# A change to a kernel

A Trainium2 kernel in raw Bass for eight cores. Each change is traced through the code before it is run; then its result is given, and at the end why.

## The inputs

From the reference program:

~~~python
D_MODEL = 1024
BATCH = 1
SEQ = 2048
DEPTH = 1
N_MEM = 256
GLA_HEADS = 4
GLA_DK = D_MODEL // 16
GLA_DV = D_MODEL // 8
GLA_RANK = 16
GLA_GATE_NORM = 16.0
GLA_CHUNK = 64
SB_HEADS = 4
SB_DH = D_MODEL // 16
SB_BLOCK = 128
SB_GROUPS = 8
MEM_HEADS = 4
MEM_DH = D_MODEL // 16
GLA_QK_W = GLA_HEADS * GLA_DK
GLA_V_W = GLA_HEADS * GLA_DV
SB_W = SB_HEADS * SB_DH
MEM_W = MEM_HEADS * MEM_DH
D_MIX = GLA_V_W + SB_W + MEM_W
SPLIT_NAMES = ("gla_q", "gla_k", "gla_v", "gla_gate", "gla_alpha",
               "sb_q", "sb_k", "sb_v", "sb_gate", "mem_q", "mem_gate")
SPLIT_SIZES = (GLA_QK_W, GLA_QK_W, GLA_V_W, GLA_V_W, GLA_RANK,
               SB_W, SB_W, SB_W, SB_W, MEM_W, MEM_W)
D_IN = 3088
ALPHA = (2.0 * DEPTH) ** 0.25
BETA = (8.0 * DEPTH) ** -0.25
LN_EPS = 1e-5
RMS_EPS = 1e-6
kernel_name = "gla_stickbreaking_memxattn_deepnorm_hybrid"
_drawn_inputs = setup_inputs
def setup_inputs(seed: int = 0) -> dict:
    key = jax.random.key(seed)
    ks = jax.random.split(key, 10)
    x = jax.random.normal(ks[0], (BATCH, SEQ, D_MODEL), jnp.float32)
    mem = jax.random.normal(ks[1], (BATCH, N_MEM, D_MODEL), jnp.float32)
    col_scale = np.full((D_IN,), D_MODEL ** -0.5, np.float32)
    off = 0
    for name, n in zip(SPLIT_NAMES, SPLIT_SIZES):
        if name in ("gla_v", "sb_v"):
            col_scale[off:off + n] *= BETA
        off += n
    w_in = jax.random.normal(ks[2], (DEPTH, D_MODEL, D_IN), jnp.float32) * jnp.asarray(col_scale)
    w_alpha2 = jax.random.normal(ks[3], (DEPTH, GLA_RANK, GLA_QK_W), jnp.float32) * GLA_RANK ** -0.5
    b_alpha = 0.1 * jax.random.normal(ks[4], (DEPTH, GLA_QK_W), jnp.float32)
    gla_norm_w = 1.0 + 0.02 * jax.random.normal(ks[5], (DEPTH, GLA_DV), jnp.float32)
    mkv_scale = np.concatenate([np.full((MEM_W,), D_MODEL ** -0.5, np.float32),
                                np.full((MEM_W,), D_MODEL ** -0.5 * BETA, np.float32)])
    w_mem_kv = jax.random.normal(ks[6], (DEPTH, D_MODEL, 2 * MEM_W), jnp.float32) * jnp.asarray(mkv_scale)
    w_out = jax.random.normal(ks[7], (DEPTH, D_MIX, D_MODEL), jnp.float32) * (D_MIX ** -0.5 * BETA)
    ln_g = 1.0 + 0.02 * jax.random.normal(ks[8], (DEPTH, D_MODEL), jnp.float32)
    ln_b = 0.02 * jax.random.normal(ks[9], (DEPTH, D_MODEL), jnp.float32)
    return {"x": x, "mem": mem, "w_in": w_in, "w_alpha2": w_alpha2, "b_alpha": b_alpha,
            "gla_norm_w": gla_norm_w, "w_mem_kv": w_mem_kv, "w_out": w_out,
            "ln_g": ln_g, "ln_b": ln_b}
def setup_inputs(seed=0):
    import zlib
    import numpy as np
    out = dict(_drawn_inputs(seed))
    spreads = {}
    factors = {'mem': 6.657,
     'b_alpha': 6.255,
     'gla_norm_w': 43.02,
     'w_mem_kv': 5.744,
     'ln_g': 8.984,
     'ln_b': 8.555}
    for name, (base, spread) in spreads.items():
        noise = np.random.default_rng([zlib.crc32(name.encode()), seed]).standard_normal(out[name].shape)
        drawn = base * np.exp(spread * noise) if base else spread * noise
        out[name] = __import__('jax').numpy.asarray(drawn.astype(out[name].dtype))
    for name, factor in factors.items():
        out[name] = (out[name] * factor).astype(out[name].dtype)
    return out
~~~

## The kernel

This version passes the check below. Parts that the changes do not touch are left out, as marked.

~~~python
import concourse.bass as bass
from concourse import mybir
from concourse.alu_op_type import AluOpType as ALU
from contextlib import ExitStack
F32 = mybir.dt.float32
F32R = mybir.dt.float32r
I32 = mybir.dt.int32
AX = mybir.AxisListType
ACT = mybir.ActivationFunctionType
CORES = 8
P = 128
T = 2048
D = 1024
KC = D // P
OWN = T // CORES
TILES = OWN // P
NPAIR = T // OWN
NPRE = NPAIR - 1
BANK = 512
N_MEM = 256
GLA_H, DK, DV, RANK = 4, 64, 128, 16
# ... lines 22 to 24 left out
W = PAIRS * P
MB = N_MEM // P
HW = SB_H * DH
SCALE = DH ** -0.5
GATE_NORM = 16.0
ALPHA = 2.0 ** 0.25
LN_EPS, RMS_EPS = 1e-5, 1e-6
# ... lines 32 to 40 left out
XQ = 4
GATE_COLS = [GG, GG + 2 * P, SG, MG]
X_OWN = 2
HALF, LO_ROW, BIAS_ROW = P // 2, 2 * RANK, 3 * RANK
STACK = HALF + BIAS_ROW + 1
W_EARLY = (GLA_H, GLA_H + 1)
# ... lines 47 to 50 left out
def three_passes(hi, lo, x_hi, x_lo):
    return ((hi, x_hi), (hi, x_lo), (lo, x_hi))
def project_own(nc, ins, ident, later, x_hi, x_lo, x_raw, wk, wvka, q_both, gate, gv, qs, att, kd, end_decay, mem_out, o_sb, state, scratch, units_ps, k_ps, block, sems):
    UNITS = ["gk", "ga", "gq", "mq", "sq", "gv0", "km", "vm", "sv", "sk"]
    ITEMS = ["gk0", "gk1", "gk2", "gk3", "ga", "gq0", "gq1", "mq", "sq", "gv0", "mem", "km", "vm", "wvka0", "wvka1", "wk", "next"]
    PIECES = {"gk": XQ, "gq": 2}
    MEM = 0
# ... lines 58 to 68 left out
    NB = 2
    with ExitStack() as ctx:
        sb = lambda n, s, d=F32: ctx.enter_context(nc.sbuf_tensor(n, s, d))
# ... lines 72 to 95 left out
        bank = ctx.enter_context(nc.psum_tensor("own_bank", [P, 5, BANK], F32))
# ... lines 97 to 129 left out
        def places(name):
            at = place[name]
# ... lines 132 to 169 left out
        def head_rows(h):
            return slice(h % 2 * DK, h % 2 * DK + DK)
# ... lines 172 to 189 left out
        def _(pool):
            nc.gpsimd.memset(places("ga")[0][:, 0:KC * P].bitcast(F32), 0.0).then_inc(pads_set, 1)
            pool.wait_ge(pads_set, 1)
            for pad in mq_pad:
                for half in range(2):
                    rows = slice((1 - half) * DH, (2 - half) * DH)
# ... lines 196 to 218 left out
        def _(act):
            load_table(nc, EXP_LN_SET)
            def round_item(name):
# ... lines 222 to 234 left out
                nc.scalar.activation(hi, raw, ACT.Copy).then_inc(rounded, 1)
            def take(name):
                act.wait_ge(acc_ready, unit_at[name] + 1)
                acc = of_unit(name)
                if name in TAKEN_BY_ACT:
                    if name == "vm":
                        last = nc.scalar.activation(vm, acc, ACT.Copy)
                    elif name == "gv0":
                        last = nc.scalar.activation(gv[:, :, 0:2 * P], acc, ACT.Copy)
                    else:
                        for a in range(2):
                            last = nc.scalar.activation(qk[:, :, W + a * P:W + (a + 1) * P],
                                                        acc[:, a, :].rearrange("p (s t) -> p s t", t=P), ACT.Copy)
                    last.then_inc(evacuated_act, 1)
                    return
                if name == "km":
                    last = nc.scalar.activation(km[0], acc, ACT.Copy)
                else:
                    to = q_both if name == "sq" else mq_pad[0]
                    for half in range(2):
                        rows = slice(half * DH, (half + 1) * DH)
                        last = nc.scalar.activation(to[rows, half::2, :], acc[rows], ACT.Copy)
                last.then_inc(act_taken, 1)
            def softplus():
# ... lines 259 to 262 left out
                nc.scalar.activation(view, view, ACT.Exp, scale=-1.0).then_inc(soft_exp, 1)
                act.wait_ge(soft_exp, 1)
                nc.scalar.activation(view, view, ACT.Ln, bias=1.0).then_inc(log_done, 1)
            def take_g(s):
                act.wait_ge(summed, PAIRS * (s + 1))
                nc.scalar.activation(fac[:, s, FROM_START, :].rearrange("p (a t) -> p a t", t=P),
                                     gsum[:, :, s * P:(s + 1) * P], ACT.Copy, scale=1.0 / GATE_NORM).then_inc(g_copied, 1)
            def factors(s):
# ... lines 271 to 273 left out
                nc.scalar.activation(fac[:, s], fac[:, s], ACT.Exp, scale=-1.0).then_inc(fac_done, 1)
            def exps(s):
                act.wait_ge(top_done, s + 1)
                for h in range(MEM_H):
                    scores = wide_ps[:, h // 2, h % 2 * N_MEM:(h % 2 + 1) * N_MEM]
                    last = nc.scalar.activation(probs[:, s, h, :], scores, ACT.Exp, bias=top[:, s, h:h + 1], scale=SCALE,
                                                accum_out=total[:, s, h:h + 1])
                last.then_inc(exp_done, 1)
            def copy_probs(s):
# ... lines 283 to 285 left out
                nc.scalar.activation(probsT[:, :, :].rearrange("p (b j) t -> p b j t", b=2),
                                     wide_ps.rearrange("p b (j t) -> p b j t", t=P), ACT.Copy
                                     ).then_inc(pt_done, 1)
            def spread_queries(s, b):
# ... lines 290 to 294 left out
                for l, c in list(enumerate(LEVELS))[2 * b:2 * b + 2]:
                    for half in range(2):
                        rows = slice(half * DK, (half + 1) * DK)
                        last = nc.scalar.activation(
                            spread[rows, l, :, half, :].rearrange("p a (b r) -> p a b r", r=c),
                            fac[rows, s, l, :].rearrange("p (a b u r) -> p a b u r", a=PAIRS, u=2, r=c)[:, :, :, 1, :], ACT.Copy)
                last.then_inc(spread_done, 1)
            for q in range(XQ):
                act.wait_ge(x_loaded[q], 16)
                (hi,), raw = x_quarter(q, x_hi)
                nc.scalar.activation(hi, raw, ACT.Copy).then_inc(x_rounded, 1)
# ... lines 306 to 338 left out
            nc.scalar.activation(kd[:, :], kd_ps, ACT.Copy).then_inc(natural, 1)
# ... lines 340 to 347 left out
        def _(dve):
# ... lines 349 to 352 left out
            def take(name):
# ... lines 354 to 358 left out
                if name in ("sq", "mq"):
                    hi, lo = (q_both, q_both) if name == "sq" else mq_pad
                    for half in range(2):
                        rows = slice(half * DH, (half + 1) * DH)
                        to = slice((1 - half) * DH, (2 - half) * DH) if name == "sq" else rows
# ... lines 364 to 374 left out
            def maxima(s):
# ... lines 376 to 379 left out
                nc.vector.tensor_scalar(top[:, s, :], top[:, s, :], -SCALE, None, ALU.mult).then_inc(top_done, 1)
            def take_memory(s):
# ... lines 382 to 385 left out
                nc.vector.tensor_tensor(mem_out[:, s, :].rearrange("p (h d) -> p h d", d=DH),
                                        mo_ps[:, s, :].rearrange("p (h d) -> p h d", d=DH),
                                        inverse[:, s, :].rearrange("p (h a) -> p h a", a=1).to_broadcast([P, MEM_H, DH]),
                                        ALU.mult).then_inc(mo_read, 1)
# ... lines 390 to 392 left out
            def multiply(s):
                dve.wait_ge(fac_done, s + 1)
                dve.wait_ge(*taken("gq"))
                for l, c in enumerate(LEVELS):
                    view = blocks(fac[:, s, l, :], c)
                    nc.vector.tensor_tensor(view, roles(s, c), view, ALU.mult)
                if s == 0:
                    nc.vector.tensor_tensor(fac[:, s, TO_END, :], qk[:, s, 0:W], fac[:, s, TO_END, :], ALU.mult)
                    nc.vector.tensor_copy(end_decay[:, :], fac[:, s, FROM_START, :].rearrange(
                        "p (a t) -> p a t", t=P)[:, :, P - 1:P].rearrange("p a b -> p (a b)"))
                nc.vector.tensor_tensor(qs[:, s, :], qk[:, s, W:2 * W], fac[:, s, FROM_START, :], ALU.mult).then_inc(m_done, 1)
            def overlay(s, first, end):
# ... lines 405 to 407 left out
                for l in range(first, end):
# ... lines 409 to 411 left out
                    if l == NL:
                        ins_ = nc.vector.copy_predicated(
                            att[:, s], ident[:, :].bitcast(I32).rearrange("p (h t) -> p h t", h=1).to_broadcast([P, GLA_H, P]),
                            kq_ps[:, s * GLA_H:(s + 1) * GLA_H].rearrange("p (h a) -> p h a", a=1).to_broadcast([P, GLA_H, P]))
                    else:
                        c, shape = LEVELS[l], "p (h b r) -> p h b r"
                        ins_ = nc.vector.copy_predicated(
                            att[:, s].rearrange("p h (b u r) -> p h b u r", u=2, r=c)[:, :, :, 1, :],
                            level_mask[:, l, :].bitcast(I32).rearrange(shape, h=1, r=c).to_broadcast([P, GLA_H, P // (2 * c), c]),
                            lev_ps(l // 2)[:, (l % 2) * W:(l % 2 + 1) * W].rearrange(shape, h=GLA_H, r=c))
# ... lines 422 to 438 left out
            for a in range(PAIRS):
                last = nc.vector.tensor_scalar(logit[:, a, :], logit_ps[:, a * OWN:(a + 1) * OWN], b2[:, a:a + 1], None, ALU.add)
# ... lines 441 to 447 left out
            for s in range(TILES):
                for a in range(PAIRS):
                    cols = slice(s * P, (s + 1) * P)
                    nc.vector.tensor_tensor_scan(gsum[:, a, cols], unit[:, :], soft[:, a, cols], 0.0, ALU.mult, ALU.add
# ... lines 452 to 469 left out
            nc.vector.tensor_tensor(same_token, qk[:, :, 0:W], qk[:, :, W:2 * W], ALU.mult).then_inc(same_done, 1)
# ... lines 471 to 478 left out
        def _(pe):
            def run(name, *between):
# ... lines 481 to 490 left out
                acc, at = units_ps[u % NB], MEM if name in ("km", "vm") else X_OWN
# ... lines 492 to 495 left out
                if name == "ga":
                    w = whi[:, 0:KC * P].rearrange("p (k c) -> p k c", c=P)
                    for k in range(KC):
                        for x in (x_hi, x_lo):
                            last = nc.tensor.matmul(acc[:, 0:OWN], w[:, k, :], x[:, at, k, :],
                                                    start=(k == 0 and x is x_hi), stop=(k == KC - 1 and x is x_lo))
                elif name == "gk":
                    for q in range(XQ):
                        pe.wait_ge(x_split, q + 1)
                        pe.wait_ge(*split_done(f"gk{q}"))
                        for a, n in ((a, n) for a in range(2) for n in range(KC // XQ)):
                            k, at_ = q * KC // XQ + n, (q * 2 + a) * KC // XQ + n
                            ws = (w[:, at_ * P:(at_ + 1) * P] for w in (whi, wlo))
                            for i, (w, x) in enumerate(three_passes(*ws, x_hi[:, at, k], x_lo[:, at, k])):
                                last = nc.tensor.matmul(acc[:, a * OWN:(a + 1) * OWN], w, x, start=(k == 0 and a == 0 and i == 0),
                                                        stop=(k == KC - 1 and a == 1 and i == 2), skip_group_check=True)
                elif name in ("vm", "gv0", "sv"):
                    for i in range(2):
                        for k in range(KC):
# ... lines 515 to 519 left out
                            for n, (w, x) in enumerate(three_passes(*ws, x_hi[:, at, k], x_lo[:, at, k])):
                                last = nc.tensor.matmul(acc[:, i * 2 * P:(i + 1) * 2 * P], x[:, i * P:(i + 1) * P], w,
                                                        start=(k == 0 and n == 0), stop=(k == KC - 1 and n == 2))
                else:
                    for a in range(2):
                        if a and name == "gq":
                            pe.wait_ge(*split_done("gq1"))
                        for k in range(KC):
                            work_before(a, k)
                            ws = (w[:, (a * KC + k) * P:(a * KC + k + 1) * P] for w in (whi, wlo))
                            for n, (w, x) in enumerate(three_passes(*ws, x_hi[:, at, k], x_lo[:, at, k])):
# ... lines 531 to 540 left out
            def scores(s):
# ... lines 542 to 544 left out
                for h in range(MEM_H):
                    out_ = wide_ps[:, h // 2, h % 2 * N_MEM:(h % 2 + 1) * N_MEM]
                    q = [m[:, h, s * P:(s + 1) * P] for m in mq_pad]
                    for n, (a, b) in enumerate(three_passes(*q, km[0][:, h // 2, :], km[1][:, h // 2, :])):
# ... lines 549 to 566 left out
            def level_bank(s, b):
# ... lines 568 to 571 left out
                for l in range(2 * b, min(2 * b + 2, NL)):
                    for a in range(PAIRS):
                        at = (l % 2) * W + a * P
                        last = nc.tensor.matmul(lev_ps(b)[:, at:at + P], fac[:, s, l, a * P:(a + 1) * P],
                                                spread[:, l, a, :, :].rearrange("p h r -> p (h r)"), start=True, stop=True)
                last.then_inc(lev_ready, 1)
            def keys_queries():
                pe.wait_ge(same_done, 1)
                for s in range(TILES):
                    for a in range(PAIRS):
                        at = s * GLA_H + 2 * a
                        last = nc.tensor.matmul(kq_ps[:, at:at + 2], same_token[:, s, a * P:(a + 1) * P], of_half[:, :],
# ... lines 584 to 609 left out
def stick_prefix(nc, ins, x_hi, x_lo, x_raw, wk, wvka, q_both, v_ps, kt_ps, ident, k_all, ga_all, o_sb, gate, w2_raw, w2, low_0, low_t, k_ps, block, sems, own):
# ... lines 611 to 616 left out
    OUT_STEPS = slice(0, 2), slice(2, 4)
    GATE_STEPS = [(LAST - 1, 0), (LAST - 1, 2), (LAST, 0), (LAST, 1), (LAST, 2)]
    with ExitStack() as ctx:
        sb = lambda n, s, d=F32: ctx.enter_context(nc.sbuf_tensor(n, s, d))
# ... lines 621 to 653 left out
        HEAD_ROWS = [(slice(half * DH, (half + 1) * DH), slice(half, None, 2)) for half in range(2)]
        QUARTERS = SB_H
        def turned(n):
            return [(i, i * P) for i in range(2)] if n < SB_H else [(slice(0, 2), 0)]
# ... lines 658 to 666 left out
        def quarter(j, h):
            ks = slice(h * KC // QUARTERS, (h + 1) * KC // QUARTERS)
# ... lines 669 to 680 left out
        def low_columns(b):
            cols = slice((b - 1) * BANK, min(b * BANK, NPRE * OWN - BANK))
            return cols, k_ps[0:RANK, 0:cols.stop - cols.start]
# ... lines 684 to 713 left out
        def _(pool):
# ... lines 715 to 729 left out
            for b in range(1, KC // 2):
# ... lines 731 to 733 left out
                cols, _ = low_columns(b)
                nc.gpsimd.tensor_copy(low_t[HALF:HALF + RANK, cols], low_t[0:RANK, cols].bitcast(F32)).then_inc(low_copied, 1)
            pool.wait_ge(low_copied, KC // 2 - 1)
        @block.scalar
        def _(act):
            def round_x(j, h):
# ... lines 740 to 743 left out
                nc.scalar.activation(hi, raw, ACT.Copy).then_inc(x_rounded, 1)
            def sigmoids(n):
# ... lines 746 to 752 left out
                nc.scalar.activation(beta[:, s], z, ACT.Sigmoid, scale=SCALE)
                nc.scalar.activation(keep[:, s], z, ACT.Sigmoid, scale=-SCALE).then_inc(sig_done, 1)
            def round_keys(j):
# ... lines 756 to 760 left out
                for rows, heads in HEAD_ROWS:
                    last = nc.scalar.activation(k_both[rows, j % 2, heads, :], kt_ps[rows, :].rearrange("p (a t) -> p a t", a=2), ACT.Copy)
                last.then_inc(kt_rounded, 1)
            def round_values(j):
# ... lines 765 to 771 left out
                nc.scalar.activation(v_both[:, j % 2, :, :, 0, :], v_ps[:, :].rearrange("p (i h d) -> p i h d", i=2, d=DH),
                                     ACT.Copy).then_inc(v_rounded, 1)
            def take_gla(j, i):
                act.wait_ge(k_ready, 2 * (j - 1) + i + 1)
                nc.scalar.activation(k_all[:, j - 1, i, :], k_ps[:, 0:HW], ACT.Copy)
                nc.scalar.activation(ga_all[:, j - 1, i, :], k_ps[:, HW:HW + RANK], ACT.Copy).then_inc(k_taken, 1)
            def round_wT(n):
# ... lines 779 to 781 left out
                for i, first in turned(n):
                    last = nc.scalar.activation(wT_words(0, n)[:, i, first:], turned_words()[:, i, first:], ACT.Copy)
                last.then_inc(wt_rounded, 1)
            def round_gate_weights(g):
# ... lines 786 to 790 left out
                nc.scalar.activation(hi, raw, ACT.Copy).then_inc(gw_rounded, 1)
            def round_low(b):
                act.wait_ge(low_turned, b + 1)
                cols, turned = low_columns(b)
                nc.scalar.activation(low_t[0:RANK, cols], turned, ACT.Copy).then_inc(low_rounded, 1)
            def move_output(act, c):
                heads = OUT_STEPS[c]
                act.wait_ge(av_done, SB_H * LAST + heads.stop)
                nc.scalar.activation(o_sb[0:DH, heads, :], ob[DH:2 * DH, heads, :], ACT.Copy).then_inc(o_moved, 1)
# ... lines 800 to 808 left out
            for n in range(NUNIT):
# ... lines 810 to 820 left out
                if n == NUNIT - 1:
# ... lines 822 to 824 left out
                    for i in range(2):
                        last = nc.scalar.activation(hi[:, i], raw[:, i], ACT.Copy)
# ... lines 827 to 836 left out
                if n == SB_H:
                    act.wait_ge(w2_loaded, 16)
                    nc.scalar.activation(w2[:, :], w2_raw[:, :], ACT.Copy).then_inc(w2_rounded, 1)
                if (j, h) == (LAST, 1):
                    act.wait_ge(low_set, 2)
                    act.wait_ge(low_turned, 1)
                    for rows in (slice(0, RANK), slice(HALF, HALF + RANK)):
                        last = nc.scalar.activation(low_0[rows, :], k_ps[0:RANK, :], ACT.Copy)
# ... lines 845 to 856 left out
        def _(dve):
# ... lines 858 to 874 left out
            def weights(n):
# ... lines 876 to 889 left out
                for t in range(TILES):
                    k = keep[:, ring, t, 0:seen(j, t)][:, ::-1]
                    last = nc.vector.tensor_tensor_scan(prod[:, s, t, 0:seen(j, t)][:, ::-1], k, k,
                                                        1.0 if j == 0 else before[:, t, :], ALU.mult, ALU.bypass)
# ... lines 894 to 896 left out
                for tiles in ([slice(t, t + 1) for t in range(TILES)] if j == 0 else [slice(0, TILES)]):
                    keys = seen(j, tiles.start)
                    last = nc.vector.tensor_tensor(prod[:, s, tiles, 1:keys + 1], beta[:, ring, tiles, 0:keys],
                                                   prod[:, s, tiles, 1:keys + 1], ALU.mult)
# ... lines 901 to 907 left out
            def sum_output(dve, c):
                dve.wait_ge(o_moved, c + 1)
                for h in range(SB_H)[OUT_STEPS[c]]:
                    last = nc.vector.tensor_tensor(o_sb[HEAD_ROWS[h % 2][0], h // 2 * 2, :], ob[0:DH, h, :], o_sb[0:DH, h, :], ALU.add)
                last.then_inc(o_summed, 1)
            def split_low(b):
                dve.wait_ge(low_rounded, b + 1)
                cols, turned = low_columns(b)
                nc.vector.tensor_tensor(low_t[LO_ROW:LO_ROW + RANK, cols], turned, low_t[0:RANK, cols].bitcast(F32), ALU.subtract
                                        ).then_inc(low_done, 1)
            def take_gate(g):
                dve.wait_ge(gate_sig, g + 1)
                for a in range(2):
                    view = gate_view(g)[:, a]
                    last = nc.vector.tensor_tensor(view, view, gate_bank(g)[:, a], ALU.mult)
# ... lines 923 to 971 left out
        def _(pe):
            def products(j):
# ... lines 974 to 978 left out
                def keys(a):
                    ops = [(w[:, k, :], x[:, k, :]) for k in range(KC) for w, x in three_passes(wk[0][:, a], wk[1][:, a], *xs)]
                    group(kt_ps[:, a * OWN:(a + 1) * OWN], ops, (kt_taken, j) if a == 0 else None, kt_ready if a else None)
                def by_token(out, i, cols, wait, signal):
                    ops = [(x[:, k, i * P:(i + 1) * P], w[:, k, cols]) for k in range(KC) for w, x in three_passes(*wvka, *xs)]
                    group(out, ops, wait, signal)
                def gla(i):
                    by_token(k_ps[:, 0:HW + RANK], i, slice(HW, VKA),
                             (k_taken, 2 * (j - 1) + i) if j > 1 or i else (own["overlaid"], own["overlays"]), k_ready)
                def values(i):
                    by_token(v_ps[:, i * HW:(i + 1) * HW], i, slice(0, HW), (v_taken, j) if i == 0 else None,
# ... lines 990 to 999 left out
            def gate_products(g):
# ... lines 1001 to 1003 left out
                for a in range(2):
                    ops = [op for k in range(KC) for op in three_passes(whi[:, a, k], wlo[:, a, k], x_hi[:, X_OWN, k], x_lo[:, X_OWN, k])]
                    for n, (w, x) in enumerate(ops):
                        first, last = n == 0, n == len(ops) - 1
# ... lines 1008 to 1018 left out
            def scores(n):
# ... lines 1020 to 1027 left out
                for t in range(TILES):
                    out, queries = zs[:, n % 2, t * OWN:(t + 1) * OWN], slice(t * P, (t + 1) * P)
# ... lines 1030 to 1032 left out
            def turn(n):
# ... lines 1034 to 1036 left out
                for i in range(2):
                    for t in range(i if n < SB_H else 0, TILES):
                        at = (i * TILES + t) * P
                        last = nc.tensor.transpose(tb[:, at:at + P], prod[:, n % PROD, t, 1 + i * P:1 + (i + 1) * P], ident[:])
                last.then_inc(w_turned, 1)
            def weighted_sum(n):
# ... lines 1043 to 1046 left out
                for i in range(2):
                    first = i * P if n < SB_H else 0
                    for part in range(2):
                        last = nc.tensor.matmul(ob[:, h, first:], v_both[:, j % 2, i, h, :, :].rearrange("p b d -> p (b d)"),
# ... lines 1051 to 1053 left out
                                                skip_group_check=True)
# ... lines 1055 to 1113 left out
def gla_prefix(nc, ins, x_hi, x_lo, x_words, wk, k_all, ga_all, ident, later, w2, low_0, low_t, low_words, k_ps, gate, gv, mem_out, o_sb, w_raw, w_early, late, loads, block, sems, stick):
    with ExitStack() as ctx:
        sb = lambda n, s, d=F32: ctx.enter_context(nc.sbuf_tensor(n, s, d))
# ... lines 1117 to 1123 left out
        g_hi, g_lo = own_parts(x_hi), own_parts(x_lo)
# ... lines 1125 to 1186 left out
        def _(act):
            def softplus(p, step=None):
# ... lines 1189 to 1195 left out
                if step in (None, 1):
                    act.wait_ge(abs_done, p + 1)
                    nc.scalar.activation(view, view, ACT.Exp, scale=-1.0).then_inc(exp_done, 1)
                if step in (None, 2):
                    act.wait_ge(exp_done, p + 1)
                    nc.scalar.activation(view, view, ACT.Ln, bias=1.0).then_inc(ln_done, 1)
            def round_la(p):
# ... lines 1203 to 1205 left out
                nc.scalar.activation(la_parts[0][:, p % 2], la[:, p % 2], ACT.Copy).then_inc(la_rounded, 1)
            def decays(p, i):
# ... lines 1208 to 1210 left out
                nc.scalar.activation(dec[:, p % 2, i, :], cum[:, 0:W], ACT.Exp, scale=1.0 / GATE_NORM).then_inc(dec_done, 1)
            def round_kd(p, *tile):
# ... lines 1213 to 1215 left out
                nc.scalar.activation(kd_hi[:, p % 2, *tile], dec[:, p % 2, *tile], ACT.Copy).then_inc(kd_rounded, 1)
            def round_x(p, i):
# ... lines 1218 to 1221 left out
                nc.scalar.activation(x_hi[:, p % 2, i], x_raw[p % 2][:, i], ACT.Copy).then_inc(x_rounded, 1)
# ... lines 1223 to 1245 left out
            for p in range(1, NPRE):
# ... lines 1247 to 1257 left out
                if p == NPRE - 3:
                    act.wait_ge(ahead_gated, 2)
                    act.wait_ge(v1_ready, 1)
                    nc.scalar.activation(g_hi[:, :, GLA_H:KC], gate[:, :, GLA_H:KC], ACT.Copy).then_inc(ahead_rounded, 1)
            act.wait_ge(wv_loaded, 16)
            act.wait_ge(m_done, NPRE - 1)
            nc.scalar.activation(wv0[0], wv_raw, ACT.Copy).then_inc(w_rounded, 1)
            for b in range(KC // 2):
                act.wait_ge(m_done, NPRE + b)
                nc.scalar.activation(mt_hi[:, b], mt[:, 2 * b:2 * b + 2, :], ACT.Copy).then_inc(mt_rounded, 1)
            act.wait_ge(later_loaded, 16 * len(loads))
            act.wait_ge(cum_ready, 2 * NPRE)
            for n, k in enumerate(W_EARLY):
                nc.scalar.activation(w_early[0][:, n], w_raw[:, k], ACT.Copy).then_inc(w_rounded, 1)
        @block.vector
        def _(dve):
# ... lines 1274 to 1282 left out
            def decay_keys(p, *tile):
                dve.wait_ge(dec_done, 2 - tile[0] if tile else 2 * p + 2)
                nc.vector.tensor_tensor(dec[:, p % 2, *tile], dec[:, p % 2, *tile], k_all[:, p, *tile], ALU.mult).then_inc(kd_done, 1)
# ... lines 1286 to 1293 left out
            def gate_ahead(first, parts):
                dve.wait_ge(stick["gate_taken"], len(GATE_COLS))
                view = gate[:, :, first:first + 2, :]
                for s in range(TILES):
                    last = nc.vector.tensor_tensor(view[:, s], parts[:, s], view[:, s], ALU.mult)
                last.then_inc(ahead_gated, 1)
            nc.vector.tensor_scalar(up_to_r[:, :], later[:, :], -1.0, 1.0, ALU.mult, ALU.add).then_inc(rounded_set, 1)
# ... lines 1301 to 1312 left out
            gate_ahead(GLA_H + 2, mem_ps.rearrange("p (s c) t -> p s c t", s=TILES))
# ... lines 1314 to 1320 left out
            for p in range(1, NPRE):
# ... lines 1322 to 1333 left out
                if p == 3:
                    dve.wait_ge(stick["o_summed"], 2)
                    gate_ahead(GLA_H, o_sb[:, 0::2, :].rearrange("p c (s t) -> p s c t", t=P))
                if p == NPRE - 3:
                    dve.wait_ge(ahead_rounded, 1)
                    nc.vector.tensor_tensor(g_lo[:, :, GLA_H:KC], gate[:, :, GLA_H:KC], g_hi[:, :, GLA_H:KC].bitcast(F32),
# ... lines 1340 to 1352 left out
            for half in range(2):
                rows = slice(half * DK, (half + 1) * DK)
# ... lines 1355 to 1358 left out
        def _(pe):
            def logits(p):
# ... lines 1361 to 1369 left out
                for i in range(2):
                    at = (first + i) * P
                    last = nc.tensor.matmul(logit[p % 2][:, i * W:(i + 1) * W], low[:, at:at + P], w2[:, :],
                                            start=True, stop=True)
                last.then_inc(logit_ready, 1)
            def sums(p, i):
# ... lines 1376 to 1381 left out
                ops = [(later_r, part[:, p % 2, i, :]) for part in la_parts]
                if p or not i:
                    before = (p % 2, 1) if not i else ((p - 1) % 2, 0)
                    ops += [(up_to_r, part[:, before[0], before[1], :]) for part in la_parts]
                for n, (a, b) in enumerate(ops):
                    last = nc.tensor.matmul(cum[:, 0:W], a[:, :], b, start=(p == 0 and i == 1 and n == 0), stop=(n == len(ops) - 1),
                                            skip_group_check=True)
                last.then_inc(cum_ready, 1)
            def outer(p, i, ks):
                pe.wait_ge(*((x_split, 2 * (p - 1) + i + 1) if p else (stick["near_split"], i + 1)))
                pe.wait_ge(kd_split, p + 2 if p else 2 - i)
                for k in ks:
# ... lines 1394 to 1396 left out
                    cols = slice(k * P, (k + 1) * P)
                    ops = three_passes(x_hi[:, p % 2, i, cols], x_lo[:, p % 2, i, cols], kd_hi[:, p % 2, i, :], kd_lo[:, p % 2, i, :])
                    for n, (x, kd) in enumerate(ops):
                        last = nc.tensor.matmul(mt[:, k, :], x, kd, start=(p == 0 and i == 1 and k % 2 == 0 and n == 0),
                                                stop=(p == NPRE - 1 and i == 1 and k % 2 == 1 and n == 2),
                                                skip_group_check=True)
# ... lines 1403 to 1406 left out
            def own_values(i, ks=range(KC)):
# ... lines 1408 to 1410 left out
                for k in ks:
                    cols = slice(k * 2 * P, (k + 1) * 2 * P)
                    for n, (w, x) in enumerate(three_passes(wv1[0][:, cols], wv1[1][:, cols], own_hi[:, k], own_lo[:, k])):
# ... lines 1414 to 1455 left out
            for k in range(KC):
                if k % 2 == 0:
                    pe.wait_ge(mt_split, k // 2 + 1)
                for a, words in enumerate((wv0, wv1)):
                    rows = slice(a * P, (a + 1) * P)
                    cols = [w[:, k * 2 * DV:(k + 1) * 2 * DV] for w in words]
                    for n, (m, w) in enumerate(three_passes(mt_hi[:, k // 2, k % 2, rows], mt_lo[k // 2][:, k % 2, rows], *cols)):
                        last = nc.tensor.matmul(s_ps[:, a, :], m, w, start=(k == 0 and a == 0 and n == 0),
                                                stop=(k == KC - 1 and a == 1 and n == 2), skip_group_check=True)
# ... lines 1465 to 1479 left out
def finish_own(nc, ident, gate, gv, qs, att, kd, end_decay, o_sb, k_all, x_hi, x_lo, wk, w_raw, w_early, late, x_own, nw, ln_w, ln_c, out, block, prefix):
    AHEAD = range(GLA_H, KC)
    BEHIND = range(GLA_H)
    W_ORDER = [*AHEAD, *BEHIND]
    EARLY = len(W_EARLY)
    with ExitStack() as ctx:
        sb = lambda n, s, d=F32: ctx.enter_context(nc.sbuf_tensor(n, s, d))
        sem = lambda n: ctx.enter_context(nc.semaphore(n))
        last_place = late["mt_hi"][:, :, :, :].rearrange("p b k c -> p (b k c)").rearrange("p (n d) -> p n d", d=D)
        hi_places = [*(w[:, :, :, :].rearrange("p a k c -> p (a k c)").rearrange("p (n d) -> p n d", d=D) for w in wk), last_place]
        lo_places = [x[:, 0:2].rearrange("p s k t -> p (s k t)").rearrange("p (n d) -> p n d", d=D) for x in (x_hi, x_lo)]
        def w_parts(k):
            n = W_ORDER.index(k)
            if n < EARLY:
                return [w[:, n] for w in w_early]
            n -= EARLY
            return hi_places[n // 2][:, n % 2], lo_places[n // GLA_H][:, n % GLA_H]
        state = state_of(k_all)
        square_sum = sb("square_sum", [P, TILES, GLA_H])
        rms = sb("rms", [P, TILES, GLA_H])
        newton = sb("newton", [P, 2, TILES, 2 * GLA_H])
# ... lines 1501 to 1507 stand in the diff
        gated = gate
        bank = ctx.enter_context(nc.psum_tensor("mix_bank", [P, 8, BANK], F32))
        y_ps = lambda s, c: bank[:, 2 * s + c, :]
        o_bank = (bank[:, 5, :], bank[:, 7, :])
        st_ps = bank[:, 7, 0:PAIRS * DV]
        turned_bank = (4, 6)
        w_rounded, w_split = sem("wo_rounded"), sem("wo_split")
        consts_set = sem("consts_set")
        o_ready, st_ready, st_done = sem("o_ready"), sem("st_ready"), sem("st_done")
        squared, mean_ln, rms_done, refined, o_read = (sem(n) for n in ("squared", "mean_ln", "rms_done", "rms_refined", "o_read"))
        mt_ready, gated_done, hi_done, lo_done = (sem(n) for n in ("mt_ready", "gated_done", "hi_done", "lo_done"))
        y_ready, y_read, stats_done, aggregated, var_ln, rstd_done, dev_refined, scaled, weighted, shifted, final, out_stored, act_refined = (
# ... lines 1520 to 1525 stand in the diff
        def head_rows(h):
            return slice(h % 2 * DK, h % 2 * DK + DK)
        @block.gpsimd
        def _(pool):
            pool.wait_ge(scaled, 1)
            nc.gpsimd.tensor_tensor(y[:, 0, :], y[:, 0, :], ln_c[:, :], ALU.add).then_inc(shifted, 1)
        @block.scalar
        def _(act):
            def round_w(first, end):
                for k in W_ORDER[first:end]:
                    nc.scalar.activation(w_parts(k)[0], w_raw[:, k, :], ACT.Copy).then_inc(w_rounded, 1)
            def root_mean_square(s):
                act.wait_ge(o_ready, s + 1)
                for h in range(GLA_H):
                    last = nc.scalar.activation(mixed[:, s, h * DV:(h + 1) * DV], o_bank[s][:, h * DV:(h + 1) * DV], ACT.Square,
                                                scale=SCALE, accum_out=square_sum[:, s, h:h + 1])
                last.then_inc(squared, 1)
                act.wait_ge(squared, s + 1)
                nc.scalar.activation(rms[:, s, :], square_sum[:, s, :], ACT.Ln, bias=eps[:, 0:1], scale=1.0 / DV).then_inc(mean_ln, 1)
                act.wait_ge(mean_ln, s + 1)
                nc.scalar.activation(rms[:, s, :], rms[:, s, :], ACT.Exp, scale=-0.5).then_inc(rms_done, 1)
            def round_gated(s):
                act.wait_ge(gated_done, s + 1)
                nc.scalar.activation(g_hi[:, s, 0:GLA_H], gated[:, s, 0:GLA_H], ACT.Copy).then_inc(hi_done, 1)
            def deviation(s):
                act.wait_ge(aggregated, s + 1)
                nc.scalar.activation(rstd[:, s:s + 1], mean_var[:, s, 1:2], ACT.Ln, bias=eps[:, 1:2]).then_inc(var_ln, 1)
                act.wait_ge(var_ln, s + 1)
                nc.scalar.activation(rstd[:, s:s + 1], rstd[:, s:s + 1], ACT.Exp, scale=-0.5).then_inc(rstd_done, 1)
            act.wait_ge(prefix["s_ready"], 1)
            round_w(EARLY, 6)
            act.wait_ge(consts_set, 3)
            root_mean_square(0)
            round_w(6, 7)
            root_mean_square(1)
            round_w(7, KC)
            round_gated(0)
# ... lines 1563 to 1576 stand in the diff
            nc.scalar.activation(y[:, 0, :], y[:, 0, :], ACT.Copy, scale=rstd[:, 0:1]).then_inc(scaled, 1)
            deviation(1)
            act.wait_ge(rstd_done, 2)
            refine_last()
            act.wait_ge(shifted, 1)
            act.dma_start(out[0], y[:, 0, :]).then_inc(out_stored, 16)
            for half in range(2):
                act.wait_ge(final, half + 1)
                act.dma_start(out[1, :, HALVES[half]], y[:, 1, HALVES[half]]).then_inc(out_stored, 16)
            act.wait_ge(out_stored, 48)
        @block.vector
        def _(dve):
            nc.vector.memset(eps[:, 0:1], RMS_EPS).then_inc(consts_set, 1)
            nc.vector.memset(eps[:, 1:2], LN_EPS).then_inc(consts_set, 1)
            nc.vector.memset(eps[:, 2:3], 1.5).then_inc(consts_set, 1)
            def update_state():
                dve.wait_ge(st_ready, 1)
                for a in range(PAIRS):
                    for half in range(2):
                        rows, cols = slice(half * DK, (half + 1) * DK), slice(half * DV, (half + 1) * DV)
                        last = nc.vector.scalar_tensor_tensor(state[rows, 1, a, cols], state[rows, 0, a, cols], end_decay[rows, a:a + 1],
                                                              st_ps[rows, a * DV:(a + 1) * DV], ALU.mult, ALU.add)
                last.then_inc(st_done, 1)
            def split_w(first, end):
                for n in range(first, end):
                    dve.wait_ge(w_rounded, n - EARLY + 1)
                    k = W_ORDER[n]
                    split_weights(nc.vector, k).then_inc(w_split, 1)
            def refine(n, step, counter, root, value, scale, addend):
                width = root.shape[-1]
                v, a = newton[:, n, step, 0:width], newton[:, n, step, GLA_H:GLA_H + width]
                at = step * 4
                nc.vector.tensor_scalar(v, value, scale, addend, ALU.mult, ALU.add).then_inc(counter, 1)
                nc.vector.scalar_tensor_tensor(a, root, -0.5, root, ALU.mult, ALU.mult).then_inc(counter, 1)
                dve.wait_ge(counter, at + 2)
                nc.vector.tensor_tensor(a, a, v, ALU.mult).then_inc(counter, 1)
                dve.wait_ge(counter, at + 3)
                nc.vector.scalar_tensor_tensor(root, a, 1.5, root, ALU.add, ALU.mult).then_inc(counter, 1)
                dve.wait_ge(counter, at + 4)
            def take_gla(s):
                dve.wait_ge(rms_done, s + 1)
                refine(0, s, refined, rms[:, s, :], square_sum[:, s, :], 1.0 / DV, RMS_EPS)
                nc.vector.scalar_tensor_tensor(
                    mixed[:, s, :].rearrange("p (h d) -> p h d", d=DV), o_bank[s].rearrange("p (h d) -> p h d", d=DV),
                    SCALE, rms[:, s, :].rearrange("p (h a) -> p h a", a=1).to_broadcast([P, GLA_H, DV]),
                    ALU.mult, ALU.mult).then_inc(o_read, 1)
            def gating(s):
                dve.wait_ge(mt_ready, s + 1)
                nc.vector.scalar_tensor_tensor(gated[:, s, 0:GLA_H, :], bank[:, turned_bank[s], :].rearrange("p (c t) -> p c t", t=P),
                                               nw[:, 0:1], gate[:, s, 0:GLA_H, :], ALU.mult, ALU.mult).then_inc(gated_done, 1)
            def lower_part(s):
                dve.wait_ge(hi_done, s + 1)
                nc.vector.tensor_tensor(g_lo[:, s, 0:GLA_H], gated[:, s, 0:GLA_H], g_hi[:, s, 0:GLA_H].bitcast(F32), ALU.subtract
# ... lines 1630 to 1644 stand in the diff
                    return
                dve.wait_ge(rstd_done, s + 1)
                refine(1, s, dev_refined, rstd[:, s:s + 1], mean_var[:, s, 1:2], 1.0, LN_EPS)
            dve.wait_ge(prefix["gate_taken"], len(GATE_COLS))
            update_state()
            split_w(EARLY, 6)
            take_gla(0)
            split_w(6, 7)
            take_gla(1)
            gating(0)
            split_w(7, KC)
            lower_part(0)
            gating(1)
            lower_part(1)
            residual(0, 0)
            residual(0, 1)
# ... lines 1661 to 1668 stand in the diff
                                               ALU.mult, ALU.add).then_inc(final, 1)
        @block.tensor
        def _(pe):
            def add_to_state():
                for h in range(GLA_H):
                    at = h // 2 * P + h % 2 * DK
                    last = nc.tensor.matmul(st_ps[head_rows(h), h // 2 * DV:(h // 2 + 1) * DV], kd[:, at:at + DK],
                                            gv[:, 0, h * DV:(h + 1) * DV], start=True, stop=True)
                last.then_inc(st_ready, 1)
            def attend(s):
                pe.wait_ge(*((st_done, 1) if s else (prefix["s_done"], 2)))
                for a in range(PAIRS):
                    nc.tensor.matmul(o_bank[s][:, a * 2 * DV:(a + 1) * 2 * DV], qs[:, s, a * P:(a + 1) * P], state[:, s, a, :],
                                     start=(a == 0), stop=False, skip_group_check=True)
                for h in range(GLA_H):
                    last = nc.tensor.matmul(o_bank[s][:, h * DV:(h + 1) * DV], att[:, s, h, :], gv[:, s, h * DV:(h + 1) * DV],
                                            start=False, stop=(h == GLA_H - 1), skip_group_check=True)
                last.then_inc(o_ready, 1)
            def turn_mixed(s):
                pe.wait_ge(o_read, s + 1)
# ... lines 1689 to 1701 stand in the diff
            pe.wait_ge(prefix["ahead_split"], 1)
# ... lines 1703 to 1719 stand in the diff
    "w_k": (P, 2 * D), "w_vka": (2, P, KC // 2 * VKA), "w_decay": (STACK, GLA_H * DK), "w_alpha2": (2 * RANK, GLA_H * DK),
    "gla_norm_w": (1, DV), "w_out": (P, KC, D), "ln_g": (1, D), "ln_b": (1, D),
}
def hybrid_layer(nc, ins, out):
    with ExitStack() as ctx:
        tensor = lambda c, n, s, d=F32: c.enter_context(nc.sbuf_tensor(n, s, d))
        two = lambda c, n, s: [tensor(c, f"{n}_{part}", s, F32R) for part in ("hi", "lo")]
        sb = lambda n, s: tensor(ctx, n, s)
        ident, later = sb("ident", [P, P]), sb("later", [P, P])
        w2_raw = sb("w2_raw", [STACK, GLA_H * DK])
        w2_parts = ctx.enter_context(nc.sbuf_tensor("w2_parts", [STACK, GLA_H * DK], F32R))
        low_0 = ctx.enter_context(nc.sbuf_tensor("low_0", [STACK, BANK], F32R))
        low_words = ctx.enter_context(nc.sbuf_tensor("low_words", [P, NPRE * OWN - BANK], F32R))
        low_t = low_words[0:STACK]
        gate = sb("gate", [P, TILES, KC, P])
        gv = sb("gv", [P, TILES, GLA_H * DV])
        qs = sb("qs", [P, TILES, W])
        att = sb("att", [P, TILES, GLA_H, P])
        kd, end_decay = sb("kd", [P, W]), sb("end_decay", [P, PAIRS])
# ... lines 1739 to 1762 left out
        x_own = sb("x_own", [P, TILES, D])
# ... lines 1764 to 1768 left out
        loads = [*((w_raw[:, k:k + quarter], ins["w_out"][:, k:k + quarter]) for k in (4, 6, 0, 2)), (x_own[:, :, :], ins["x_own"]),
# ... lines 1770 to 1773 left out
        finish_own(nc, ident, gate, gv, qs, att, kd, end_decay, o_sb, k_all, x_hi, x_lo, wk, w_raw, w_early, late, x_own, nw, ln_w, ln_c, out, block, prefix)
# ... lines 1775 to 1780 left out
def lay_out(inputs):
# ... lines 1782 to 1786 left out
    cols = lambda at, n: w_in[:, at:at + n]
    vka = np.concatenate([cols(SV, HW), cols(GK, HW), cols(GA, RANK)], axis=1)
    w_decay = np.zeros((STACK, GLA_H * DK), a["w_alpha2"].dtype)
# ... lines 1790 to 1794 left out
    gk = by_quarter(chunks(cols(GK, 2 * P)), 2)
    shared = {
        "w_decay": w_decay,
        "w_own": np.stack([chunks(cols(c, 2 * P)) for c in D_COLS.values()]),
        "w_gate": np.stack([chunks(cols(c, 2 * P)) for c in GATE_COLS]),
        "w_mem": np.stack([chunks(w_kv[:, 0:HW]), rows(w_kv[:, HW:2 * HW]).reshape(P, 2 * D)]),
        "w_gv": np.stack([rows(cols(GV + n * 2 * P, 2 * P)).reshape(P, 2 * D) for n in range(2)]),
        "w_ga": np.concatenate([rows(cols(GA, RANK)).reshape(P, KC * RANK), a["b_alpha"][0].reshape(PAIRS, P).T], axis=1),
        "w_k": chunks(cols(SK, HW)),
# ... lines 1804 to 1810 left out
    for c in range(CORES):
# ... lines 1812 to 1814 left out
        own = {"x_gk": np.concatenate([by_quarter(xT[0], 1), gk], axis=2), "xT": xT[1:], "x_pre": np.stack(by_tile[1:]), "x_own": by_tile[0]}
# ... lines 1816 to 1824 left out
~~~

## The check

Each version is built for the chip and then run in the instruction-level simulator with its race detector on. The run must end, and the outputs must be finite and agree with the reference within bounds. A version can fail by a data race, a semaphore race, a deadlock, NaN or inf, wrong values, a read of memory that it has not written, or a refusal by the build. The simulator fills memory that was never written with NaN and refuses most reads of bytes that still belong to an earlier tile.

## Change 1, to the kernel above

~~~diff
--- before.py
+++ after.py
@@ -1501,7 +1501,7 @@
         mixed = o_sb[:, :, :].rearrange("p h t -> p (h t)").rearrange("p (s c) -> p s c", s=TILES)
         eps = sb("eps", [P, 3])
         g_hi, g_lo = own_parts(x_hi), own_parts(x_lo)
-        stats = sb("stats", [P, TILES, 2, 6])
+        stats = mixed[:, 0, 0:TILES * 4 * 6].rearrange("p (s c k) -> p s c k", s=TILES, c=4)
         mean_var = sb("mean_var", [P, TILES, 2])
         rstd = sb("rstd", [P, TILES])
         y = x_own
@@ -1520,6 +1520,9 @@
             sem(n) for n in ("y_ready", "y_read", "stats_done", "aggregated", "var_ln", "rstd_done", "dev_refined", "scaled",
                              "weighted", "shifted", "final", "out_stored", "act_refined"))
         HALVES = slice(0, D // 2), slice(D // 2, D)
+        PIECES = HALVES, (HALVES[0], slice(D // 2, D * 3 // 4), slice(D * 3 // 4, D))
+        COUNTED = D // 2, D // 4
+        y_of = lambda s, cols: y_ps(s, cols.start // (D // 2))[:, cols.start % (D // 2):(cols.stop - 1) % (D // 2) + 1]
         def split_weights(engine, k):
             hi, lo = w_parts(k)
             return engine.tensor_tensor(lo, w_raw[:, k, :], hi.bitcast(F32), ALU.subtract)
@@ -1563,14 +1566,12 @@
             round_gated(1)
             deviation(0)
             def refine_last():
-                root, var, a = rstd[:, 1:2], newton[:, 1, 1, 0:1], newton[:, 1, 1, GLA_H:GLA_H + 1]
-                nc.scalar.activation(var, mean_var[:, 1, 1:2], ACT.Identity, bias=eps[:, 1:2]).then_inc(act_refined, 1)
+                root, a = rstd[:, 1:2], newton[:, 1, 1, GLA_H:GLA_H + 1]
                 nc.scalar.activation(a, root, ACT.Copy, scale=root).then_inc(act_refined, 1)
+                act.wait_ge(act_refined, 1)
+                act.wait_ge(aggregated, TILES + 1)
+                nc.scalar.activation(a, a, ACT.Identity, scale=newton[:, 1, 1, 0:1], bias=eps[:, 2:3]).then_inc(act_refined, 1)
                 act.wait_ge(act_refined, 2)
-                nc.scalar.activation(a, a, ACT.Copy, scale=var).then_inc(act_refined, 1)
-                act.wait_ge(act_refined, 3)
-                nc.scalar.activation(a, a, ACT.Identity, scale=-0.5, bias=eps[:, 2:3]).then_inc(act_refined, 1)
-                act.wait_ge(act_refined, 4)
                 nc.scalar.activation(root, root, ACT.Copy, scale=a).then_inc(act_refined, 1)
             act.wait_ge(dev_refined, 4)
             act.wait_ge(weighted, 1)
@@ -1630,15 +1631,19 @@
                                         ).then_inc(lo_done, 1)
             def residual(s, c):
                 dve.wait_ge(y_ready, 2 * s + c + 1)
-                cols = HALVES[c]
-                nc.vector.scalar_tensor_tensor(y[:, s, cols], x_own[:, s, cols], ALPHA, y_ps(s, c), ALU.mult, ALU.add
+                cols = PIECES[s][c]
+                nc.vector.scalar_tensor_tensor(y[:, s, cols], x_own[:, s, cols], ALPHA, y_of(s, cols), ALU.mult, ALU.add
                                                ).then_inc(y_read, 1)
                 dve.wait_ge(y_read, 2 * s + c + 1)
-                nc.vector.bn_stats(stats[:, s, c, :], y[:, s, cols]).then_inc(stats_done, 1)
+                for n in range(cols.start // COUNTED[s], cols.stop // COUNTED[s]):
+                    nc.vector.bn_stats(stats[:, s, n, :], y[:, s, n * COUNTED[s]:(n + 1) * COUNTED[s]]).then_inc(stats_done, 1)
             def weight(s):
-                dve.wait_ge(stats_done, 2 * s + 2)
-                nc.vector.bn_aggr(mean_var[:, s, :], stats[:, s].rearrange("p c k -> p (c k)")).then_inc(aggregated, 1)
+                dve.wait_ge(stats_done, (2, 6)[s])
+                nc.vector.bn_aggr(mean_var[:, s, :], stats[:, s, 0:D // COUNTED[s]].rearrange("p c k -> p (c k)")).then_inc(aggregated, 1)
                 dve.wait_ge(aggregated, s + 1)
+                if s == TILES - 1:
+                    nc.vector.tensor_scalar(newton[:, 1, 1, 0:1], mean_var[:, s, 1:2], -0.5, -0.5 * LN_EPS, ALU.mult, ALU.add
+                                            ).then_inc(aggregated, 1)
                 nc.vector.scalar_tensor_tensor(y[:, s, :], y[:, s, :], mean_var[:, s, 0:1], ln_w[:, :], ALU.subtract, ALU.mult
                                                ).then_inc(weighted, 1)
                 if s == TILES - 1:
@@ -1661,8 +1666,9 @@
             weight(0)
             residual(1, 0)
             residual(1, 1)
+            residual(1, 2)
             weight(1)
-            dve.wait_ge(act_refined, 5)
+            dve.wait_ge(act_refined, 3)
             dve.wait_ge(weighted, 2)
             for half in range(2):
                 nc.vector.scalar_tensor_tensor(y[:, 1, HALVES[half]], y[:, 1, HALVES[half]], rstd[:, 1:2], ln_c[:, HALVES[half]],
@@ -1689,13 +1695,14 @@
                 for c in range(GLA_H):
                     last = nc.tensor.transpose(bank[:, turned_bank[s], c * P:(c + 1) * P], mixed[:, s, c * P:(c + 1) * P], ident[:])
                 last.then_inc(mt_ready, 1)
-            def project(s, c, k):
+            def project(s, cols, k):
                 n = W_ORDER.index(k)
-                if s == 0 and c == 0 and n >= EARLY:
+                if s == 0 and cols.start == 0 and n >= EARLY:
                     pe.wait_ge(w_split, n - EARLY + 1)
-                ops = three_passes(g_hi[:, s, k, :], g_lo[:, s, k, :], *(w[:, HALVES[c]] for w in w_parts(k)))
+                ops = three_passes(g_hi[:, s, k, :], g_lo[:, s, k, :], *(w[:, cols] for w in w_parts(k)))
                 for i, (g, w) in enumerate(ops):
-                    last = nc.tensor.matmul(y_ps(s, c), g, w, start=(n == 0 and i == 0), stop=(n == KC - 1 and i == 2))
+                    last = nc.tensor.matmul(y_of(s, cols), g, w, start=(n == 0 and i == 0),
+                                            stop=(n == KC - 1 and i == 2), skip_group_check=(s == TILES - 1))
                 if n == KC - 1:
                     last.then_inc(y_ready, 1)
             add_to_state()
@@ -1703,17 +1710,17 @@
             pe.wait_ge(prefix["w_split"], EARLY + 1)
             for n, k in enumerate(AHEAD):
                 for s in range(TILES):
-                    for c in range(2):
-                        project(s, c, k)
+                    for cols in HALVES:
+                        project(s, cols, k)
                     if n == 0:
                         attend(s)
                 if 1 <= n <= TILES:
                     turn_mixed(n - 1)
             for s in range(TILES):
                 pe.wait_ge(lo_done, s + 1)
-                for c in range(2):
+                for cols in PIECES[s]:
                     for k in BEHIND:
-                        project(s, c, k)
+                        project(s, cols, k)
 SHAPES = {
     "x_gk": (XQ, P, D), "xT": (NPRE, P, KC, OWN), "memT": (P, KC, N_MEM), "x_pre": (NPRE, P, 2, D), "x_own": (P, TILES, D),
     "w_own": (len(D_COLS), P, 2 * D), "w_gate": (len(GATE_COLS), P, 2 * D), "w_mem": (2, P, 2 * D), "w_gv": (2, P, 2 * D), "w_ga": (P, KC * RANK + PAIRS),
~~~

### Trace

1. The diff, hunk by hunk.
 - `stats`: was its own buffer, now `mixed[:, 0, 0:48]` viewed as (2, 4, 6).
 - `PIECES`, `COUNTED`, `y_of`: tile 1 gets pieces 0:512, 512:768, 768:1024. `y_of` maps columns to banks 2s and 2s+1 of `mix_bank`.
 - `refine_last`: three ACT instructions instead of four, semaphores `act_refined` and `aggregated`, buffer `newton[:, 1, 1, 0:1]`.
 - `residual` and `weight`: pieces, more `bn_stats`, waits (2, 6), and a new `tensor_scalar` that increments `aggregated`.
 - DVE main: adds `residual(1, 2)`, and the wait on `act_refined` becomes 3.
 - `project`: takes `cols`. The AHEAD loop uses HALVES; the BEHIND loop uses PIECES.

2. Does the `stats` alias hit live data? `mixed[:, 0]` is written by ACT's Square in `root_mean_square(0)`, then by DVE in `take_gla(0)`, and is read by PE in `turn_mixed(0)`. The last transpose increments `mt_ready`, and `gating(0)` on DVE waits `mt_ready >= 1` before any `bn_stats`. The Squares are ordered ahead of `take_gla(0)` through `squared`, `mean_ln` and `rms_done`. The 48 columns lie inside tile 0's row. Earlier users of `o_sb` precede this region's first writer by the old path. The alias closes on the `mt_ready` wait.

3. Are all read words of `stats` written? Tile 0: COUNTED is 512; piece 0 gives range(0, 1) and piece 1 gives range(1, 2), two records, and `bn_aggr` reads `0:2`. Tile 1: COUNTED is 256; piece 0:512 gives n = 0, 1; piece 512:768 gives n = 2; piece 768:1024 gives n = 3. That makes four records of equal count, and `bn_aggr` reads `0:4`. Increments of `stats_done` total 2 + 1 + 1 + 1 + 1 = 6, matching `(2, 6)[s]`. Each `bn_stats` reads y after the `y_read` wait. Values are right.

4. `y_read` and `y_ready` counts. PE increments `y_ready` only at n = 7, which is k = 3 in BEHIND: once per piece, 2 for tile 0 and 3 for tile 1. The DVE waits are 1, 2, 3, 4, 5, so the last is `2 * 1 + 2 + 1` = 5. `y_read` waits run 1 to 5 with one increment each. No deadlock here.

5. `y_of` indices. 0:512 gives bank 2s, columns 0 to 511 % 512 + 1 = 512. 512:1024 gives bank 2s+1, columns 0:512. 512:768 gives columns 0:256, since 767 % 512 + 1 = 256. 768:1024 gives 256:512. For s = 1 the last two are halves of the one bank 3. The W_ORDER index n is 0 for k = 4, and its first matmul covers all 512 columns of bank 3 with `start`. The later halves carry no `start`, so their `has_written` bits remain set and they accumulate. Splitting columns leaves the sum the same. The group check is skipped for tile 1. The w_split wait now tests `cols.start == 0`, which is piece 0 of tile 0, the same place as before.

6. `refine_last`. Instruction 1: a = root·root, act_refined 1. The wait for 1 precedes instruction 2. It also waits `aggregated >= 3`. Increments of `aggregated`: `bn_aggr(0)` gives 1, `bn_aggr(1)` gives 2, the new `tensor_scalar` gives 3. That last one writes -0.5·var - 0.5·LN_EPS. Instruction 2 yields a·v + 1.5, the Newton factor 1.5 - 0.5(var + eps)root². Instruction 3 multiplies root by a after `act_refined >= 2`. The DVE wait is 3. The arithmetic matches the old chain, and `eps[:, 2:3]` is covered by `consts_set` 3.

7. Can the shared `aggregated` be met by the wrong increment? `deviation(1)` waits 2; the third increment comes from DVE after its own `wait_ge(aggregated, 2)`. So 2 always means both `bn_aggr` are complete. `newton[:, 1, 1, 0:1]` has no other writer now, because `weight(1)` returns before `refine`. The operands are [P, 1] in SBUF on every engine involved. No semaphore race.

8. Does DVE read a bank that PE is still writing? For tile 0, piece 0 is bank 0 and piece 1 is bank 1. While DVE reads bank 0, PE writes bank 1; while DVE reads bank 1, PE is on bank 2. For tile 1, piece 0 is bank 2, and while it is read PE writes bank 3. All are different banks.

9. Tile 1, piece 1. PE runs k = 0..3, three matmuls each, into `bank[:, 3, 0:256]`, and the last one increments `y_ready` to 4. PE then goes straight on with `for cols in PIECES[s]` to `bank[:, 3, 256:512]`, twelve more matmuls of 256 columns. Nothing between them waits: `pe.wait_ge(lo_done, s + 1)` stands outside the piece loop, and the w_split wait is only for s = 0. DVE's `residual(1, 1)` waits `y_ready >= 4` and then reads `y_of(1, 512:768)` = `bank[:, 3, 0:256]` on all 128 partitions. The bytes are disjoint, but the bank and the four quadrants are the same.

10. Is there some order that keeps the two apart? `residual(1, 1)` does not wait for 5. PE does not wait for `y_read`. Neither direction has an edge. The Trainium skill's PSUM page says a TensorE write and a VectorE read on the same bank and quadrant collide even at disjoint columns, and that guarding must be by bank. Could DVE always be late enough to miss it? Each piece of 256 columns is about 12 × 107 ns = 1.3 µs warm on PE. In the same span after `y_ready` 3, DVE does a 512-wide `scalar_tensor_tensor` and two 256-wide `bn_stats`, also slightly over 1 µs of stream time. So the read of piece 1 plausibly starts near the beginning of PE's piece 2, in the middle of its window. Even a late DVE would leave the pair unordered. Before the change, each `y_ready` increment closed a full bank, so this pair is new.

11. Remaining places. The final pass reads `y[:, 1]` after `weighted >= 2` and `act_refined >= 3`; its halves are unchanged. Removing the `stats` buffer frees space. The ACT copy for tile 0 still follows `dev_refined` and `weighted`.

12. Weighing. Counts, aliasing and arithmetic all close. One fault is left: PE writing columns 256:512 of bank 3 while `residual(1, 1)` reads columns 0:256 of it, with no ordering. The forecast is a PSUM bank conflict, reported as a data race. The residual doubt is whether the detector judges banks at whole-bank level when the bytes are disjoint.

Verdict before the run: it fails with a data race (chance of passing: 12 in 100).

### Result

The version failed with a data race.

~~~text
PsumBankConflict: PSUM bank conflict (core 0): DVE READ(mix_bank) and the earlier PE WRITE(mix_bank) both use PSUM bank 3, partitions 0-31, and nothing orders them: the earlier instruction is PE instruction #2770 and engine DVE is only synchronized with PE instructions through #2758.
Prior Instruction I-5124 :  PE Matmult out=[dt.float32@mix_bank_set+1792:[[4096, 128], [1, 256]]] in=[dt.float32r@mt_hi_set+1792:[[2048, 128], [1, 256]], dt.float32r@x_lo_set+5504:[[6144, 128], [1, 128]]] start_tensor_calc=False stop_tensor_calc=True tile_size=(128, 128) tile_position=(0, 0)  update:S[y_ready]++1
Current Instruction I-4961 : DVE TensorScalarPtr wait:S[y_ready]>=4 out=[dt.float32@x_own_set+1536:[[2048, 128], [1, 256]]] in=[dt.float32@x_own_set+1536:[[2048, 128], [1, 256]], 1.189207115002721, dt.float32@mix_bank_set+1536:[[4096, 128], [1, 256]]] op0=AluOpType.mult reverse0=False op1=AluOpType.add reverse1=False apply_transpose=False is_tensor_scalar_addr=False is_scalar_tensor_tensor=True is_tensor_tensor_scan=False negate_second_output=False  update:S[y_read]++1
~~~

## Trying a fix

Steps 9 and 10 found this fault. PE #2770 (I-5124) is the last matmul into bank 3 from +1792, columns 256:512; I-4961 is `residual(1, 1)`, admitted by `y_ready` 4 and reading from +1536. PE #2758, twelve matmuls earlier, ends the first half.

~~~diff
--- before.py
+++ after.py
@@ -1720,4 +1720,6 @@
                 pe.wait_ge(lo_done, s + 1)
                 for cols in PIECES[s]:
+                    if cols.start % (D // 2):
+                        pe.wait_ge(y_read, 2 * s + 2)
                     for k in BEHIND:
                         project(s, cols, k)
~~~

Only `slice(768, 1024)` of tile 1 starts inside a bank, so PE waits there for `y_read` 4, posted by the very instruction that reads columns 0:256. That read needs only `y_ready` 4, already posted by PE, and `weight(0)` needs nothing later from PE, so no cycle arises. The accumulation is unchanged, and piece 2 is read after `y_ready` 5. The remaining risk is a fault in the aliased `stats` or the shortened Newton chain that the first error hid. Chance of passing: 91 in 100.

The patched version passed the check.

The pass confirms that `y_read` 4 orders piece 2's products after `residual(1, 1)`'s read, and no second fault showed; nothing was run on a chip. The wait cures the fault with just the missing order. It gives up the overlap of piece 2's products with that read and with the DVE work queued before it. Tile 1 keeps three pieces. No other printed piece shares a bank with its predecessor.

## Why change 1 failed

The rule that decides the case is that two engines using one PSUM bank and quadrant must be ordered, even at disjoint columns. It comes from the Trainium skill's page "PSUM — Partial Sum Buffer" and from the message. Before the change each `y_ready` increment closed a whole bank, so PE's next products always went to another bank than the one DVE was reading.

The chip is exposed too: the skill page measured error 1004 and mostly wrong data for the colliding read when accesses overlap. Whether they overlap in this kernel was not run.

The trace in hindsight. The forecast was right. Step 9 decided it by finding the pair with no wait between, and step 10 added the rule by bank.

Step 1 says "three ACT instructions instead of four"; the old `refine_last` issued five, each incrementing `act_refined`, which is why DVE waited for 5. Nothing later rested on it.

Step 2's "by the old path" rests on left-out lines. Step 10's timing is an estimate, and the finding does not need it. The result settles step 12's doubt: the checker reports disjoint bytes of one bank. The first run stopped at this conflict; the patched version ran to the end with the `stats` alias and the shorter Newton chain in place, which agrees with steps 2, 6 and 7.

To carry over. When a PSUM output is cut into pieces signalled separately so that VectorE can start early, check that every piece TensorE may write during the read is in another bank or quadrant, or is ordered against the read, because disjoint columns of one bank and quadrant still conflict.
